# A change to a kernel

A Trainium2 kernel in raw Bass for eight cores. Each change is traced through the code before it is run; then its result is given, and at the end why.

## The inputs

From the reference program:

~~~python
D_MODEL = 1024
BATCH = 8
SEQ = 2048
DEPTH = 1
CHUNK = 128
A_GROUPS = 8
A_GROUP_DIM = D_MODEL // A_GROUPS
A_WIDTH = A_GROUPS * A_GROUP_DIM
B_HEADS = 16
B_HEAD_DIM = D_MODEL // B_HEADS
B_WIDTH = B_HEADS * B_HEAD_DIM
DILATED_PATTERNS = ((128, 1), (512, 4), (2048, 16))
N_BRANCHES = 2
D_FF = 4 * D_MODEL
EPS = 1e-6
IN_SPLITS = (A_WIDTH, 2 * A_WIDTH, 2 * A_WIDTH + B_WIDTH, 2 * A_WIDTH + 2 * B_WIDTH,
             2 * A_WIDTH + 3 * B_WIDTH, 2 * A_WIDTH + 3 * B_WIDTH + D_MODEL)
IN_COLS = 2 * A_WIDTH + 3 * B_WIDTH + N_BRANCHES * D_MODEL
kernel_name = "hybrid_gmlp_dilated_alibi_block"
def setup_inputs(seed: int = 0) -> dict:
    key = jax.random.key(seed)
    ks = jax.random.split(key, 20)
    f32 = jnp.float32
    def nrm(k, shape, scale):
        return jax.random.normal(k, shape, f32) * scale
    def gain(k, n):
        return 1.0 + nrm(k, (DEPTH, n), 0.02)
    return {
        "x": nrm(ks[0], (BATCH, SEQ, D_MODEL), 1.0),
        "norm_mix_pre": gain(ks[1], D_MODEL),
        "w_in": nrm(ks[2], (DEPTH, D_MODEL, IN_COLS), D_MODEL ** -0.5),
        "b_gate": nrm(ks[3], (DEPTH, N_BRANCHES, D_MODEL), 0.02),
        "ln_v_g": gain(ks[4], A_WIDTH),
        "ln_v_b": nrm(ks[5], (DEPTH, A_WIDTH), 0.02),
        "w_s": nrm(ks[6], (DEPTH, A_GROUPS, CHUNK, CHUNK), 0.5 * CHUNK ** -0.5),
        "b_s": 1.0 + nrm(ks[7], (DEPTH, A_GROUPS, CHUNK), 0.02),
        "w_a_proj": nrm(ks[8], (DEPTH, A_WIDTH, D_MODEL), A_WIDTH ** -0.5),
        "w_b_proj": nrm(ks[9], (DEPTH, B_WIDTH, D_MODEL), B_WIDTH ** -0.5),
        "w_out": nrm(ks[10], (DEPTH, D_MODEL, D_MODEL), D_MODEL ** -0.5),
        "norm_mix_post": gain(ks[11], D_MODEL),
        "norm_ffn_pre": gain(ks[12], D_MODEL),
        "w_ff1": nrm(ks[13], (DEPTH, D_MODEL, D_FF), D_MODEL ** -0.5),
        "w_ff2": nrm(ks[14], (DEPTH, D_FF, D_MODEL), D_FF ** -0.5),
        "norm_ffn_post": gain(ks[15], D_MODEL),
    }
~~~

## The kernel

This version passes the check below. Parts that the changes do not touch are left out, as marked.

~~~python
import math
from contextlib import ExitStack
import numpy as np
import ml_dtypes
import concourse.bass as bass
import concourse.mybir as mybir
from concourse.bass_utils import run_bass_kernel_spmd
F32 = mybir.dt.float32
BF16 = mybir.dt.bfloat16
AF = mybir.ActivationFunctionType
ALU = mybir.AluOpType
EPS = 1e-6
SEQ = 2048
DM = 1024
NCORES = 8
NHP = 8
class Key:
    __slots__ = ("name", "ivs", "rows", "lastw", "readers", "over")
    def __init__(self, name, ivs, rows):
        self.name, self.ivs, self.rows = name, ivs, rows
        self.lastw = None
        self.readers = []
        self.over = []
def _overlap(a, b):
    if a.rows[0] >= b.rows[1] or b.rows[0] >= a.rows[1]:
        return False
    i = j = 0
    while i < len(a.ivs) and j < len(b.ivs):
        if a.ivs[i][0] < b.ivs[j][1] and b.ivs[j][0] < a.ivs[i][1]:
            return True
        if a.ivs[i][1] <= b.ivs[j][1]:
            i += 1
        else:
            j += 1
    return False
def _covers(a, b):
    if a.rows[0] > b.rows[0] or a.rows[1] < b.rows[1]:
        return False
    i = 0
    for lo, hi in b.ivs:
        while i < len(a.ivs) and a.ivs[i][1] < hi:
            i += 1
        if i >= len(a.ivs) or a.ivs[i][0] > lo:
            return False
    return True
class Buf:
    def __init__(self, P, name, off, shape, dt):
        self.P, self.name, self.off = P, name, off
        self.shape = list(shape)
        self.es = 4 if dt == F32 else 2
        self.t = P.nc.alloc_sbuf_tensor_at("sb_" + name, [128] + self.shape, dt, offset=P.base + off)
        n = self.es
        for s in shape:
            n *= s
        self.size = n
        assert P.base + off + n <= P.nc.sbuf_usable_end, (name, off, n)
        self.cache = {}
    def __getitem__(self, idx):
        return self.t[idx]
    def key(self, *sel, rows=(0, 128)):
        sel = tuple(sel) + (None,) * (len(self.shape) - len(sel))
        c = (sel, rows)
        k = self.cache.get(c)
        if k is None:
            rng = []
            for s, n in zip(sel, self.shape):
                if s is None:
                    rng.append((0, n))
                elif isinstance(s, int):
                    rng.append((s, s + 1))
                else:
                    rng.append(s)
            strides = [1] * len(self.shape)
            for i in range(len(self.shape) - 2, -1, -1):
                strides[i] = strides[i + 1] * self.shape[i + 1]
            ivs = [(0, 1)]
            for (a, b), st, n in zip(rng, strides, self.shape):
                if (a, b) == (0, n):
                    ivs = [(lo * n, hi * n) for lo, hi in ivs]
                else:
                    ivs = [(x * n + a, x * n + b) for lo, hi in ivs for x in range(lo, hi)]
            merged = []
            for lo, hi in sorted(ivs):
                if merged and merged[-1][1] == lo:
                    merged[-1] = (merged[-1][0], hi)
                else:
                    merged.append((lo, hi))
            k = self.P.mkkey(f"{self.name}{sel}", [(self.off + lo * self.es, self.off + hi * self.es) for lo, hi in merged], rows)
            self.cache[c] = k
        return k
# ... lines 91 to 93 left out
class Plan:
    ENGS = ("pe", "act", "dve", "pool", "sp")
    def __init__(self, nc, es):
        self.nc, self.es = nc, es
        self.base = (nc.sbuf_base + 63) // 64 * 64
        self.ops = []
        self.keys = []
        self.named = {}
        self.chan_last = {}
        self.prio = 0.0
    def mkkey(self, name, ivs, rows=(0, 128)):
        k = Key(name, ivs, rows)
        for o in self.keys:
            if _overlap(k, o):
                k.over.append(o)
                o.over.append(k)
        self.keys.append(k)
        return k
    def nkey(self, name):
        k = self.named.get(name)
        if k is None:
            k = self.named[name] = Key(name, [], (0, 128))
        return k
    def bank(self, b):
        return self.nkey(("bank", b))
    def _add(self, eng, fns, cost, reads, writes, prio, nb=0, chan=None, lat=0.0, name=""):
# ... lines 120 to 122 left out
        o.prio = self.prio if prio is None else prio
        o.preds, o.order, o.succ = set(), set(), []
        isdma = nb > 0
        def need(p, raw):
            if p is None or p is o:
                return
            same = p.eng == eng and p.nb == 0 and not isdma
            if same and eng == "pe":
                o.order.add(p)
            else:
                o.preds.add(p)
# ... lines 134 to 159 left out
    def pe(self, mms, reads, banks, prio=None, name=""):
        cost = 0.0
        fns = []
        for (out, l, r, st, sp, n, slow) in mms:
            cost += max(n / 2400.0 + 0.0025, 0.050) * (0.85 if slow else 1.0)
            fns.append(lambda e, out=out, l=l, r=r, st=st, sp=sp:
                       e.matmul(out, lhsT=l, rhs=r, start=st, stop=sp, skip_group_check=True))
        return self._add("pe", fns, cost, reads, [self.bank(b) for b in banks], prio, lat=0.17, name=name)
    def tr(self, outs_ins, ident, reads, banks, prio=None, name=""):
        fns = [lambda e, a=a, b=b: e.transpose(out=a, in_=b, identity=ident) for a, b in outs_ins]
        return self._add("pe", fns, 0.06 * len(fns), reads, [self.bank(b) for b in banks], prio, lat=0.17, name=name)
    def act(self, fn, n, reads, writes, banks=(), prio=None, name="", acc=False):
        return self._add("act", [fn], (0.45 if acc else 0.23) + n / 1370.0, reads, list(writes) + [self.bank(b) for b in banks], prio, lat=0.02, name=name)
    def dve(self, fn, n, reads, writes, banks=(), prio=None, name="", rate=1):
        return self._add("dve", [fn], 0.1 + n / (870.0 * rate), reads, list(writes) + [self.bank(b) for b in banks], prio,
                         lat=0.04, name=name)
    def pool(self, fn, us, reads, writes, prio=None, name=""):
        return self._add("pool", [fn], us, reads, writes, prio, lat=0.05, name=name)
    def dma(self, q, fns, nbytes, chan, reads, writes, prio=None, name="", after=None, lat=2.0):
        if not isinstance(fns, (list, tuple)):
            fns = [fns]
        cost = (0.45 if q != "pool" else 0.7) * len(fns)
        o = self._add(q, list(fns), cost, reads, writes, prio, nb=nbytes, chan=chan, lat=lat, name=name)
        if after is not None:
            o.preds.add(after)
        return o
    def chain(self, ops):
        for a, b in zip(ops, ops[1:]):
            b.order.add(a)
# ... lines 189 to 252 left out
    def emit(self):
        nc = self.nc
        sems = {e: self.es.enter_context(nc.semaphore("s_" + e)) for e in self.ENGS}
        cnt = {e: 0 for e in self.ENGS}
        ccnt = {}
        for o in self.glob:
            if o.nb:
                c = o.chan
                if c not in sems:
                    sems[c] = self.es.enter_context(nc.semaphore("d_" + str(c)))
# ... lines 263 to 288 left out
        def replay(lst, e):
            for it in lst:
                if it[0] == "w":
                    e.wait_ge(it[1], it[2])
                else:
                    o = it[1]
                    for j, fn in enumerate(o.fns):
                        ins = fn(e)
                        if o.nb:
                            ins.then_inc(it[2], 16)
                        elif j == len(o.fns) - 1:
                            ins.then_inc(it[2], 1)
        with nc.Block() as block:
            @block.tensor
            def _(e):
                replay(lists["pe"], e)
            @block.scalar
            def _(e):
                replay(lists["act"], e)
            @block.vector
            def _(e):
                replay(lists["dve"], e)
            @block.gpsimd
            def _(e):
                replay(lists["pool"], e)
            @block.sync
            def _(e):
                replay(lists["sp"], e)
def build_nc():
    nc = bass.Bass("TRN2", target_bir_lowering=False)
    def din(name, shape, dt=F32):
        return nc.dram_tensor(name, list(shape), dt, kind="ExternalInput").ap()
# ... lines 321 to 336 left out
    out_d = nc.dram_tensor("out", [SEQ, DM], F32, kind="ExternalOutput").ap()
    vscr_d = nc.dram_tensor("v_scr", [4, 4, 128, 4, 384], BF16).ap()
    x1_d = nc.dram_tensor("x1_scr", [16, 128, DM], F32).ap()
    w1b_d = nc.dram_tensor("w1_bf", [16, 128, 2048], BF16).ap()
    w1c_d = nc.dram_tensor("w1_comb", [16, 128, 2048], BF16).ap()
    w2b_d = nc.dram_tensor("w2_bf", [4, 128, 8192], BF16).ap()
    w2c_d = nc.dram_tensor("w2_comb", [4, 128, 8192], BF16).ap()
    es = ExitStack()
    P = Plan(nc, es)
    psall = es.enter_context(nc.psum_tensor("pst", [128, 8, 512], F32))
    def ps(b):
        return psall[:, b, :]
    def psr(b, lo, hi):
        return psall[lo:hi, b, :]
    K = 1024
    def buf(name, off, shape, dt=BF16):
        return Buf(P, name, int(off), shape, dt)
    def toks(ap, i):
        c, a = i // 4, i % 4
        return ap.rearrange("(m r) d -> r m d", r=16)[c + 4 * a]
# ... lines 357 to 366 left out
    QT = [buf(f"QT{i}", (112 + 4 * i) * K, [2048]) for i in range(2)]
    KT = [buf(f"KT{i}", (120 + 4 * i) * K, [2048]) for i in range(2)]
# ... lines 369 to 373 left out
    EB = [buf(f"EB{i}", 160 * K + 2560 * i, [2, 640]) for i in range(2)]
# ... lines 375 to 379 left out
    NX, NXN = 8, 4
# ... lines 381 to 389 left out
    P.prio = -2000.0
# ... lines 391 to 398 left out
    def keep(n):
        return P.pe([(ps(2), warm[:, 0:128], warm[:], True, True, 512, False)] * n, [warm.key()], [2], prio=-3000.0)
    seq, gmm = [keep(6)], []
    for hf in range(2):
        gmm.append(P.pe([(ps(6 + hf), ones1[0:1, :], grow[0:1, 512 * hf:512 * hf + 512], True, True, 2048, False)], [ones1.key(), grow.key()],
                        [6 + hf]))
        P.dve(lambda e, hf=hf: e.tensor_copy(out=gbc[:, 512 * hf:512 * hf + 512], in_=ps(6 + hf)), 512, [],
              [gbc.key((512 * hf, 512 * hf + 512))], [6 + hf])
    def load_wqk(hp, prio, after=None):
        d = hp % 2 if hp < NHP - 1 else 2
        P.dma("pool", lambda e: e.dma_start(out=wqk[d][:].rearrange("p k c -> p (k c)"), in_=wqk_d[hp]), 1e6, f"wqk{d}", [],
              [wqk[d].key()], prio=prio, after=after)
    def load_eb(hp, prio, after=None):
        d = hp % 2
        P.dma("sp", lambda e: e.dma_start(out=EB[d][:].rearrange("p a c -> p (a c)"), in_=eb_d[hp]), 0.33e6, f"eb{d}", [], [EB[d].key()],
              prio=prio, after=after)
    def load_wv(pr, prio, after=None):
        d = pr % 2
        P.dma("pool", lambda e: e.dma_start(out=wvb[d][:].rearrange("p k c -> p (k c)"), in_=wv_d[pr]), 1e6, f"wvb{d}", [],
              [wvb[d].key()], prio=prio, after=after)
    nhalf = buf("nhalf", C0 + 1024, [4], F32)
    P.pool(lambda e: e.memset(nhalf[:], -0.5), 0.3, [], [nhalf.key()], prio=-3000)
    XORD = list(range(16))
# ... lines 422 to 431 left out
        P.pool(lambda e, i=i: e.tensor_scalar(out=stat[:, 16 + i:17 + i], in0=stat[:, i:i + 1], scalar1=1.0 / DM, scalar2=EPS, op0=ALU.mult,
                                              op1=ALU.add), 0.25, [ks], [kr], prio=pr)
        P.pool(lambda e, i=i: e.tensor_tensor(out=stat[:, 16 + i:17 + i], in0=stat[:, 16 + i:17 + i], in1=nhalf[:, 0:1], op=ALU.pow), 0.6,
               [kr, nhalf.key()], [kr], prio=pr)
        P.dve(lambda e, b=b, n=n, i=i: e.scalar_tensor_tensor(out=xn[n % NXN][:], in0=xt[b][:], scalar=stat[:, 16 + i:17 + i], in1=gbc[:],
                                                              op0=ALU.mult, op1=ALU.mult), 1024, [kx, kr, gbc.key()], [kn], prio=pr)
# ... lines 438 to 452 left out
        P.dve(lambda e, i=i: e.memset(stg[i][:, :, :, 64:128], 1.0), 2048, [], [stg[i].key()], prio=-1950 + i)
    T = 100.0
    pctr = [0]
    def pbank():
        pctr[0] += 1
        return 6 + pctr[0] % 2
    k0v = [[P.mkkey(f"KT0_{d}w{w}", [(KT0[d].off + 2 * (128 * b + 32 * w), KT0[d].off + 2 * (128 * b + 32 * w + 32)) for b in range(16)])
            for w in range(4)] for d in range(2)]
    def k0key(d, w):
        return k0v[d][w]
    first = []
    def proj_qk(hp, pos, only=range(8)):
# ... lines 465 to 489 left out
    def proj_v(pr, rng, pos):
        d = pr % 2
        for i2 in rng:
            P.prio = pos(i2)
            bk = pbank()
            mms = []
            for u in range(2):
                i = 2 * i2 + u
                for kc in range(8):
                    mms.append((ps(bk)[:, 256 * u:256 * u + 256], hT[:, kc, 128 * i:128 * i + 128], wvb[d][:, kc, :],
                                kc == 0 and u == 0, kc == 7, 256, False))
            first.append(P.pe(mms, [wvb[d].key(), hTt[2 * i2], hTt[2 * i2 + 1]], [bk]))
            o = stg[d][:, 2 * i2:2 * i2 + 2, :, :].rearrange("p t h (s c) -> p (t h) s c", s=3)[:, :, 0:3:2, :]
            P.dve(lambda e, bk=bk, o=o: e.tensor_copy(out=o, in_=ps(bk).rearrange("p (a s c) -> p a s c", a=4, s=2)), 512, [],
                  [stg[d].key((2 * i2, 2 * i2 + 2))], [bk])
            if i2 % 2 == 1:
                q = i2 // 2
                P.dma("sp", lambda e, q=q: e.dma_start(out=vscr_d[pr, q],
                                                       in_=stg[d][:, 4 * q:4 * q + 4, :, :].rearrange("p t h c -> p t (h c)")),
                      393e3, f"vs{d}_{q}", [stg[d].key((4 * q, 4 * q + 4))], [P.nkey(("vscr", pr, q))])
    def load_v(hp, prio):
        d, pr, hh = hp % 2, hp // 2, hp % 2
        src = vscr_d[pr].rearrange("c m a x -> (c m a) x")[:, 192 * hh:192 * hh + 192]
        rd = [P.nkey(("vscr", pr, q)) for q in range(4)]
        s0 = src.rearrange("(c b q) x -> c q b x", c=4, q=32)
        P.dma("sp", [lambda e, c=c: e.dma_start(out=V0[d][32 * c:32 * c + 32, :, :], in_=s0[c]) for c in range(4)], 786e3, f"v0_{d}", rd,
              [V0[d].key()], prio=prio)
        P.dma("sp", lambda e: e.dma_start(out=V1[d][:], in_=src.rearrange("(b p) x -> p b x", p=128)), 786e3, f"v1_{d}", rd, [V1[d].key()],
              prio=prio + 1)
    NCV = [3, 3, 2, 3, 3, 3, 3, 0]
    conv = []
    for g in range(16):
        conv.append(lambda g=g: P.dma("pool", lambda e: e.dma_start(out=w1b_d[g], in_=w1_d[g]), 1e6, f"cv{g % 2}", [],
                                      [P.nkey(("w1b", g))], after=anchor[0]))
    for h in range(4):
        for q in range(4):
            c = slice(2048 * h, 2048 * h + 2048)
            conv.append(lambda q=q, h=h, c=c: P.dma("pool", lambda e: e.dma_start(out=w2b_d[q][:, c], in_=w2_d[q][:, c]), 1e6, f"cv{q % 2}", [],
                                                    [P.nkey(("w2b", q, h))], after=anchor[0]))
    anchor = [None]
    pctr3 = [0]
    sctr, p0ctr, p12ctr, ectr, lctr = [0], [0], [0], [0], [0]
    def view(buf2, rows):
        return buf2[rows, :].rearrange("p (t m) -> p t m", m=128)
    def s_job(hp, p, blocks, prio):
        d = hp % 2
        P.prio = prio
# ... lines 537 to 539 left out
        for n, blk in enumerate(blocks):
            for hh in range(2):
                rows = slice(64 * hh, 64 * hh + 64)
                kv, qv = view(KT[d], rows), view(QT[d], rows)
                if p == 0:
# ... lines 545 to 547 left out
                    n0, nn = 256 * n, 16 * w
                elif p == 1:
                    c, m = blk
                    kk = KT1[d][rows, 512 * c + 128 * m:512 * c + 128 * m + 128]
# ... lines 552 to 559 left out
        W = n0 + nn
        if p == 2:
            ks = [KT[d].key((512 * (blocks[0] // 4), 512 * (blocks[0] // 4) + 512)), QT[d].key((512 * (blocks[0] // 4), 512 * (blocks[0] // 4) + 512))]
        elif p == 1:
            c = blocks[0][0]
            ks = [KT1[d].key((512 * c, 512 * c + 512)), QT[d].key((512 * c, 512 * c + 512))]
# ... lines 566 to 580 left out
        def mul(o, i0, i1, n):
            P.dve(lambda e: e.tensor_tensor(out=o, in0=i0, in1=i1, op=ALU.mult), n, rk, [pt.key()], rate=2, name="mask")
        if p == 2:
            f = lambda t: t[:, :, :].rearrange("p h (a q) -> p h a q", a=4)
# ... lines 585 to 595 left out
        return pt
    def pv_class(hp, c, p0t, p1t, p2t, prio):
        d, pr, hj = hp % 2, hp // 2, hp % 2
        sd = pr % 2
        bks = (4, 5)
        if hp >= 6:
            r = [(4, 5, 7)[(pctr3[0] + j) % 3] for j in range(2)]
            pctr3[0] += 2
            bks = tuple(r)
        if hp == NHP - 1 and c == 3:
            bks = (0, 1)
        P.prio = prio
        first = [True, True]
        def lhs(V, blk, hh):
            return V[:, blk, 64 * hh:64 * hh + 128]
        def out(hh, a0, an, m0, mn):
            o = ps(bks[hh]).rearrange("p (a m) -> p a m", a=4)
            return o[:, a0:a0 + an, m0:m0 + mn]
        for hs in (((0,), (1,)) if hp >= 6 else ((0, 1),)):
            bk = [bks[hh] for hh in hs]
            for j in range(8):
                mms = []
                for blk in (2 * j, 2 * j + 1):
                    w = 16 if blk < 15 else 8
                    for hh in hs:
                        r = p0t[j][:, hh, 256 * (blk % 2) + 4 * w * c:256 * (blk % 2) + 4 * w * c + 4 * w]
                        mms.append((out(hh, 0, 4, 8 * blk, w), lhs(V0[d], blk, hh), r.rearrange("p (a m) -> p a m", a=4), first[hh], False,
                                    4 * w, False))
                        first[hh] = False
                P.pe(mms, [V0[d].key(), p0t[j].key()], bk, name="pv0")
            for n2 in range(2):
                mms = []
                for m in (2 * n2, 2 * n2 + 1):
                    w = 64 if m < 3 else 32
                    for hh in hs:
                        r = p1t[n2][:, hh, 256 * (m % 2):256 * (m % 2) + 4 * w]
                        mms.append((out(hh, 0, 4, 32 * m, w), lhs(V1[d], 4 * c + m, hh), r.rearrange("p (a m) -> p a m", a=4), False, False,
                                    4 * w, False))
                P.pe(mms, [V1[d].key(), p1t[n2].key()], bk, name="pv1")
            mms = []
            for a in range(4):
                for hh in hs:
                    mms.append((ps(bks[hh])[:, 128 * a:128 * a + 128], stg[sd][:, 4 * c + a, hj, 64 * hh:64 * hh + 128],
                                p2t[:, hh, 128 * a:128 * a + 128], False, a == 3, 128, False))
            anchor[0] = P.pe(mms, [stg[sd].key((4 * c, 4 * c + 4)), p2t.key()], bk, name="pv2")
        P.prio = prio - 20
        lr = Lr[lctr[0] % 2]
        lctr[0] += 1
        for hh in range(2):
            lo = 64 * hh
            P.act(lambda e, hh=hh, lo=lo: e.activation(out=lr[lo:lo + 64, :], in_=psr(bks[hh], 64 - lo, 128 - lo), func=AF.Ln), 512, [],
                  [lr.key(rows=(lo, lo + 64))], [bks[hh]], name="ln")
        P.act(lambda e: e.activation(out=lr[:], in_=lr[:], func=AF.Exp, scale=-1.0), 512, [lr.key()], [lr.key()], name="rexp")
        for hh in range(2):
            lo = 64 * hh
            P.dve(lambda e, hh=hh, lo=lo: e.tensor_tensor(out=ybT[lo:lo + 64, hp, 512 * c:512 * c + 512], in0=psr(bks[hh], lo, lo + 64),
                                                          in1=lr[lo:lo + 64, :], op=ALU.mult), 512, [lr.key()],
                  [ybT.key(hp, (512 * c, 512 * c + 512), rows=(lo, lo + 64))], [bks[hh]], name="norm")
    seq += gmm
    for nm in ("w16 t0 w4 t1 w4 t2 w4 t3 w6 k0 t4 q0 t5 w4 t6 v0 t7 v1 k1 t8 q1 t9 t10 v2 t11 v3 k2 t12 q2 t13 t14 v4 t15 v5 "
               "k3 q3 v6 v7").split():
        n = int(nm[1:])
        if nm[0] == "w":
            seq.append(keep(n))
        elif nm[0] == "t":
            seq.append(trs[n])
        elif nm[0] == "v":
            proj_v(0, [n], lambda i: -1980.0 + 20 * i)
            seq.append(first[-1])
        else:
            proj_qk(0, lambda i, n: -1990.0 + 20 * i, [2 * n + (nm[0] == "q")])
            seq.append(first[-1])
    P.chain(seq)
    load_v(0, -1500.0)
    load_eb(0, -1600.0, gate[9])
    for hp in range(NHP):
        b0 = hp * T
        if hp < NHP - 1:
            load_eb(hp + 1, b0 - 10, anchor[0] or gate[15])
            if hp < NHP - 3:
                load_wqk(hp + 2, b0 + 60)
            elif hp == NHP - 3:
                load_wqk(hp + 2, b0 - 5, anchor[0])
            pv_ = hp // 2 + 1
            if pv_ < 4:
                if hp % 2 == 1 or hp == 0:
                    load_wv(pv_ if hp == 0 else pv_ + 1, b0 + 20, gate[15]) if (hp == 0 or pv_ + 1 < 4) else None
                proj_v(pv_, range(4) if hp % 2 == 0 else range(4, 8), lambda i, b0=b0: b0 - 15 + 15 * (i % 4))
        p0t = [s_job(hp, 0, [2 * j, 2 * j + 1], b0 + j * 5 - 15) for j in range(8)]
        for c in range(4):
            p1t = [s_job(hp, 1, [(c, 2 * n2), (c, 2 * n2 + 1)], b0 + (8 + 3 * c + n2) * 5 - 15) for n2 in range(2)]
            p2t = s_job(hp, 2, [4 * c + a for a in range(4)], b0 + (10 + 3 * c) * 5 - 15)
            pv_class(hp, c, p0t, p1t, p2t, b0 + (11 + 3 * c) * 5)
            if c >= 4 - NCV[hp]:
                P.prio = b0 + (11 + 3 * c) * 5 + 1
                conv.pop(0)()
            if c == 0 and hp < NHP - 1:
                proj_qk(hp + 1, lambda i, n, b0=b0, hp=hp: b0 + (12 if hp < 6 else 7) * i)
                load_v(hp + 1, b0 + (15 if hp % 2 == 0 else 40))
    gc = buf("gc", 64 * K, [16, 1024])
    yaT = buf("yaT", 96 * K, [8, 2048])
    wva = buf("wva", 144 * K, [8, 1024])
    wu = [buf(f"wu{i}", o * K, [8, 128]) for i, o in enumerate((132, 134, 140, 142, 128, 130, 136, 138))]
    Rx = buf("Rx", 160 * K, [8, 512], F32)
    wsTf = buf("wsTf", 176 * K, [1024], F32)
    BS = buf("BS", 180 * K, [1024], F32)
    wsT = buf("wsT", 184 * K, [8, 128])
    maskt = buf("maskt", 186 * K, [128], F32)
    onesf = buf("onesf", 186.5 * K, [128], F32)
    bst = [buf(f"bst{i}", 187 * K + 64 * i, [16], F32) for i in range(4)]
    epsc = buf("epsc", 187.5 * K, [16], F32)
    gv = [buf(f"gv{i}", (188 + 4 * i) * K, [1024], F32) for i in range(2)]
    hTc = [buf(f"hTc{i}", o * K, [8, 128]) for i, o in enumerate((64, 66, 68, 70, 92, 104, 160, 198, 200, 202))]
    tmpm = [buf(f"tmpm{i}", (196 + i) * K, [512]) for i in range(2)]
    M0 = 800.0
    P.prio = M0 - 100
    for q in range(4):
        P.dma("pool", lambda e, q=q: e.dma_start(out=wva[:, 2 * q:2 * q + 2, :].rearrange("p k c -> p (k c)"), in_=wva_d[q]), 1e6, f"wva{q}",
              [], [wva.key((2 * q, 2 * q + 2))], prio=M0 - 180 + q)
    P.dma("sp", lambda e: e.dma_start(out=wsTf[:], in_=wsT_d[:, :]), 0.5e6, "c3", [], [wsTf.key()])
    P.dma("sp", lambda e: e.dma_start(out=maskt[:], in_=mask_d[:, :]), 64e3, "c4", [], [maskt.key()])
    P.dma("sp", lambda e: e.dma_start(out=BS[:], in_=bs_d[0:1, :].partition_broadcast(128)), 0.5e6, "c5", [], [BS.key()])
    P.prio = M0 - 10
    P.dve(lambda e: e.tensor_scalar(out=small[:, bg_c:bg_c + 16], in0=small[:, bg_c:bg_c + 16], scalar1=0.5, scalar2=1.0, op0=ALU.mult,
                                    op1=ALU.mult), 16, [ksm], [ksm])
    P.pool(lambda e: e.memset(epsc[:], -0.5), 0.3, [], [epsc.key()])
    P.pool(lambda e: e.memset(onesf[:], 1.0), 0.3, [], [onesf.key()])
    NRAW = 7
    raw = [buf(f"raw{i}", o * K, [1024], F32) for i, o in enumerate((112, 120, 128, 136, 88, 100, 72))]
    lastexp = [o for o in P.ops if o.name == "rexp"][-1]
    def vbanks(n):
        if n < NRAW:
            return (6, 6)
        return {NRAW: (2, 3)}.get(n, (6, 7))
    def gslot(n):
        return (n + 6) % 16
    for n in range(16):
        P.prio = M0 + 4 * n
        hc = hTc[n if n < 7 else 7 + (n - 7) % 3]
        P.pool(lambda e, n=n, hc=hc: e.tensor_copy(out=hc[:].rearrange("p k (t m) -> p k t m", t=16),
                                                   in_=hT[:].rearrange("p k (t m) -> p k t m", t=16)[:, :, :, 8 * n:8 * n + 8]), 1.3,
               [hT.key()], [hc.key()], prio=M0 + 4 * n - (150 if n < 7 else 10))
        bb = vbanks(n)
        g_, b_ = gv[n % 2], bst[n % 4]
        for hf in range(2):
            P.pe([(ps(bb[hf]), hc[:, kc, :], wva[:, kc, 512 * hf:512 * hf + 512], kc == 0, kc == 7, 512, False) for kc in range(8)],
                 [hc.key(), wva.key()], [bb[hf]], name="va")
            if n < NRAW:
                r_ = raw[n]
                rk = r_.key((512 * hf, 512 * hf + 512))
                P.dve(lambda e, hf=hf, bb=bb, r_=r_: e.tensor_copy(out=r_[:, 512 * hf:512 * hf + 512], in_=ps(bb[hf])), 512, [], [rk], [bb[hf]])
                gl = P.act(lambda e, hf=hf, r_=r_, g_=g_: e.activation(out=g_[:, 512 * hf:512 * hf + 512], in_=r_[:, 512 * hf:512 * hf + 512],
                                                                      func=AF.Gelu_apprx_tanh), 512, [rk],
                           [g_.key((512 * hf, 512 * hf + 512))], name="gelu")
            else:
                gl = P.act(lambda e, hf=hf, bb=bb, g_=g_: e.activation(out=g_[:, 512 * hf:512 * hf + 512], in_=ps(bb[hf]),
                                                                      func=AF.Gelu_apprx_tanh), 512, [],
                           [g_.key((512 * hf, 512 * hf + 512))], [bb[hf]], name="gelu")
            gl.preds.add(lastexp)
            if n < NRAW:
                gl.prio = M0 + 40 + n
            P.dve(lambda e, hf=hf, g_=g_, b_=b_: e.bn_stats(out=b_[:, 6 * hf:6 * hf + 6], in_=g_[:, 512 * hf:512 * hf + 512]), 512,
                  [g_.key((512 * hf, 512 * hf + 512))], [b_.key((6 * hf, 6 * hf + 6))])
        P.dve(lambda e, b_=b_: e.bn_aggr(out=b_[:, 12:14], in_=b_[:, 0:12]), 12, [b_.key((0, 12))], [b_.key((12, 14))])
        P.pool(lambda e, b_=b_: e.tensor_scalar(out=b_[:, 14:15], in0=b_[:, 13:14], scalar1=1.0, scalar2=EPS, op0=ALU.mult, op1=ALU.add),
               0.3, [b_.key((12, 14))], [b_.key((14, 15))])
        P.pool(lambda e, b_=b_: e.tensor_tensor(out=b_[:, 15:16], in0=b_[:, 14:15], in1=epsc[:, 0:1], op=ALU.pow), 0.8,
               [b_.key((14, 15)), epsc.key()], [b_.key((15, 16))])
        P.dve(lambda e, b_=b_: e.scalar_tensor_tensor(out=b_[:, 14:15], in0=b_[:, 12:13], scalar=-1.0, in1=b_[:, 15:16], op0=ALU.mult,
                                                      op1=ALU.mult), 1, [b_.key((12, 16))], [b_.key((14, 15))])
        P.act(lambda e, n=n, g_=g_, b_=b_: e.activation(out=gc[:, gslot(n), :], in_=g_[:], func=AF.Identity, scale=b_[:, 15:16],
                                                        bias=b_[:, 14:15]), 1024, [g_.key(), b_.key((14, 16))], [gc.key(gslot(n))])
    P.prio = M0 + 20
    P.dve(lambda e: e.tensor_tensor(out=wsTf[:].rearrange("p (g t) -> p g t", g=8), in0=wsTf[:].rearrange("p (g t) -> p g t", g=8),
                                    in1=maskt[:].unsqueeze(1).broadcast_to([128, 8, 128]), op=ALU.mult), 1024, [wsTf.key(), maskt.key()],
          [wsTf.key()])
    P.dve(lambda e: e.tensor_copy(out=wsT[:].rearrange("p g t -> p (g t)"), in_=wsTf[:]), 1024, [wsTf.key()], [wsT.key()])
    for hf in range(2):
        P.pe([(ps(4 + hf), onesf[:], wsTf[:, 512 * hf:512 * hf + 512], True, True, 2048, False)], [onesf.key(), wsTf.key()], [4 + hf])
        for gi in range(4):
            g = 4 * hf + gi
            P.dve(lambda e, g=g, gi=gi, hf=hf: e.scalar_tensor_tensor(
                out=BS[:, 128 * g:128 * g + 128], in0=ps(4 + hf)[:, 128 * gi:128 * gi + 128], scalar=small[:, lb_c + g:lb_c + g + 1],
                in1=BS[:, 128 * g:128 * g + 128], op0=ALU.mult, op1=ALU.add), 128, [ksm, BS.key()], [BS.key((128 * g, 128 * g + 128))], [4 + hf],
                prio=M0 + 2)
    for g in range(8):
        o = Rx[:, g, :].rearrange("p (t b m) -> p t b m", t=16, b=4)
        P.dve(lambda e, g=g, o=o: e.tensor_copy(
            out=o, in_=BS[:, 128 * g:128 * g + 128].rearrange("p (t m) -> p t m", t=16).unsqueeze(2).broadcast_to([128, 16, 4, 8])), 512,
            [BS.key((128 * g, 128 * g + 128))], [Rx.key(g)], prio=M0 + 70 + g)
# ... lines 786 to 791 left out
    for g in range(8):
        for w in range(4):
# ... lines 794 to 798 left out
            P.act(lambda e, bk=bk, g=g, w=w: e.activation(out=yaT[:, g, 512 * w:512 * w + 512], in_=ps(bk), func=AF.Gelu_apprx_tanh), 512, [],
                  [yaT.key(g, (512 * w, 512 * w + 512))], [bk])
        anchor[0] = P.ops[-1]
        P.prio = U0 + 10 * g + 4
        conv.pop(0)()
        for n4 in range(4):
# ... lines 805 to 811 left out
            P.dve(lambda e, bk=bk, g=g, tm=tm: e.scalar_tensor_tensor(out=tm[:], in0=ps(bk), scalar=small[:, lg_c + g:lg_c + g + 1],
                                                                      in1=Rx[:, g, :], op0=ALU.mult, op1=ALU.add), 512,
                  [ksm, Rx.key(g)], [tm.key()], [bk])
            y = yv[:, g, :, 32 * n4:32 * n4 + 32]
            P.dve(lambda e, y=y, tm=tm: e.tensor_tensor(out=y, in0=y, in1=tm[:].rearrange("p (t q) -> p t q", t=16), op=ALU.mult), 512,
                  [tm.key(), yaT.key(g)], [yaT.key(g)], rate=2)
    merged = buf("merged", 64 * K, [8, 2048])
# ... lines 819 to 822 left out
    PB = [buf(f"PB{i}", (160 + 8 * i) * K, [8, 512]) for i in range(4)]
# ... lines 824 to 846 left out
    for cb in range(8):
# ... lines 848 to 854 left out
        for w in range(4):
# ... lines 856 to 860 left out
            for j in (0, 1, 3, 2):
# ... lines 862 to 867 left out
                P.pe([(pj, wb[:, j, kc, :], srcs[j][:, kc, 512 * w:512 * w + 512], kc == 0, kc == 7, 512, False) for kc in range(8)],
                     [wb.key(), sk[j]], [bkj[j]], name="g" + str(j))
                s_, m = sg[it % 2], mA[it % 2 if cb < 7 else 0]
                if j < 2:
                    P.act(lambda e, j=j, cb=cb, pj=pj, s_=s_: e.activation(out=s_[j][:], in_=pj, func=AF.Tanh, scale=0.5,
                                                                           bias=small[:, bg_c + 8 * j + cb:bg_c + 8 * j + cb + 1]), 512, [ksm],
                          [s_[j].key()], [bkj[j]], name="tanh")
                elif j == 3:
                    P.dve(lambda e, pj=pj, s_=s_: e.scalar_tensor_tensor(out=s_[1][:], in0=s_[1][:], scalar=1.0, in1=pj, op0=ALU.add,
                                                                         op1=ALU.mult), 512, [s_[1].key()], [s_[1].key()], [bkj[j]])
                else:
                    P.dve(lambda e, pj=pj, s_=s_, m=m: e.scalar_tensor_tensor(out=m[:], in0=s_[0][:], scalar=1.0, in1=pj, op0=ALU.add,
                                                                              op1=ALU.mult), 512, [s_[0].key()], [m.key()], [bkj[j]])
                    anchor[0] = P.ops[-1]
            P.dve(lambda e, cb=cb, w=w, s_=s_, m=m: e.tensor_tensor(out=merged[:, cb, 512 * w:512 * w + 512], in0=m[:], in1=s_[1][:],
                                                                    op=ALU.add), 512, [m.key(), s_[1].key()],
                  [merged.key(cb, (512 * w, 512 * w + 512))])
            prep(it, G0 + 20 * cb + 5 * w - (6 if it else 0), anchor[0])
        if conv:
            P.prio = G0 + 20 * cb + 12
# ... lines 888 to 890 left out
    xn3 = [buf(f"xn3_{i}", o * K, [1024]) for i, o in enumerate((202, 44))]
    gpost = buf("gpost", 184 * K, [1024], F32)
    gpre = buf("gpre", 188 * K, [1024], F32)
    junk3 = buf("junk3", 204 * K, [512])
    NEARLY = 4
# ... lines 896 to 898 left out
    F0 = 1200.0
    P.dma("sp", lambda e: e.dma_start(out=gpost[:], in_=gains_d[1:2, :].partition_broadcast(128)), 512e3, "gpo", [], [gpost.key()],
          prio=F0 - 5)
    P.dma("sp", lambda e: e.dma_start(out=gpre[:], in_=gains_d[2:3, :].partition_broadcast(128)), 512e3, "gpr", [], [gpre.key()],
          prio=F0 - 4)
    h2T = merged
    fgate = {}
    for i in range(16):
        P.prio = F0 + 4 * i if i >= NEARLY else G0 + 140 + 5 * (i + 1) - 2
        early = i < NEARLY
        s_, x_ = st[i % 4], xo[xslot[i]]
        junk5, junk6 = junks[0 if early else 1]
        bb = (0, 1) if i == 6 else ((4, 5), (6, 7))[(i + (i > 6)) % 2]
        kx = x_.key()
        P.dma("sp", lambda e, i=i, x_=x_: e.dma_start(out=x_[:], in_=toks(x_d, i)), 512e3, f"xo{xslot[i]}", [], [kx], prio=P.prio - 8 if not early else G0 + 120 + i)
        km = [merged.key(None, (128 * i, 128 * i + 128))]
        for hf in range(2):
            P.pe([(ps(bb[hf]), merged[:, kc, 128 * i:128 * i + 128], wout[:, kc, 512 * hf:512 * hf + 512], kc == 0, kc == 7, 512, False)
                  for kc in range(8)], km + [wout.key()], [bb[hf]], name="oproj")
            fgate[i] = P.ops[-1]
        pp = psall[:, bb[0]:bb[0] + 2, :].rearrange("p b c -> p (b c)")
        n_, t_ = xn3[0 if early else i % 2], tp[i % 2]
        rstd = lambda src, dst, eps, s_=s_: (
            P.pool(lambda e: e.tensor_scalar(out=s_[:, dst:dst + 1], in0=s_[:, src:src + 1], scalar1=1.0 / DM, scalar2=eps, op0=ALU.mult,
                                             op1=ALU.add), 0.25, [s_.key((src, src + 1))], [s_.key((dst, dst + 1))]),
            P.pool(lambda e: e.tensor_tensor(out=s_[:, dst:dst + 1], in0=s_[:, dst:dst + 1], in1=nhalf[:, 0:1], op=ALU.pow), 0.6,
                   [s_.key((dst, dst + 1)), nhalf.key()], [s_.key((dst, dst + 1))]))
        P.act(lambda e, pp=pp, s_=s_, junk5=junk5: e.activation(out=junk5[:], in_=pp, func=AF.Square, accum_out=s_[:, 0:1]), 1024, [],
              [junk5.key(), s_.key((0, 1))], bb, acc=True)
        rstd(0, 4, 4 * EPS)
        if early:
            P.dve(lambda e, pp=pp, s_=s_: e.scalar_tensor_tensor(out=pp, in0=pp, scalar=s_[:, 4:5], in1=gpost[:], op0=ALU.mult,
                                                                 op1=ALU.mult), 1024, [s_.key((4, 5)), gpost.key()], [], bb)
            P.dve(lambda e, x_=x_, pp=pp: e.tensor_tensor(out=x_[:], in0=pp, in1=x_[:], op=ALU.add), 1024, [kx], [kx], bb)
        else:
            P.dve(lambda e, pp=pp, s_=s_, t_=t_: e.scalar_tensor_tensor(out=t_[:], in0=pp, scalar=s_[:, 4:5], in1=gpost[:], op0=ALU.mult,
                                                                        op1=ALU.mult), 1024, [s_.key((4, 5)), gpost.key()], [t_.key()], bb)
            P.dve(lambda e, x_=x_, t_=t_: e.tensor_tensor(out=x_[:], in0=t_[:], in1=x_[:], op=ALU.add), 1024, [kx, t_.key()], [kx])
        P.dma("sp", lambda e, i=i, x_=x_: e.dma_start(out=x1_d[i], in_=x_[:]), 512e3, f"x1s{xslot[i]}", [kx], [P.nkey(("x1", i))])
        P.act(lambda e, x_=x_, s_=s_, junk6=junk6: e.activation(out=junk6[:], in_=x_[:], func=AF.Square, accum_out=s_[:, 5:6]), 1024, [kx],
              [junk6.key(), s_.key((5, 6))], acc=True)
        rstd(5, 7, EPS)
        P.dve(lambda e, x_=x_, s_=s_, n_=n_: e.scalar_tensor_tensor(out=n_[:], in0=x_[:], scalar=s_[:, 7:8], in1=gpre[:], op0=ALU.mult,
                                                                    op1=ALU.mult), 1024, [kx, s_.key((7, 8)), gpre.key()], [n_.key()])
        bk = 3 if i <= NEARLY else 2 + i % 2
        pbf = ps(bk).bitcast(BF16)
        P.tr([(pbf[:, 128 * kc:128 * kc + 128], n_[:, 128 * kc:128 * kc + 128]) for kc in range(8)], ident[:], [n_.key(), kid], [bk])
        kh = h2T.key(None, (128 * i, 128 * i + 128))
        P.act(lambda e, i=i, pbf=pbf: e.activation(out=h2T[:, :, 128 * i:128 * i + 128], in_=pbf.rearrange("p (k t) -> p k t", k=8),
                                                   func=AF.Copy), 1024, [], [kh], [bk])
    hid = buf("hid", 0, [16, 2, 1024])
    TB = buf("TB", 96 * K, [3, 4, 512])
    S1 = buf("S1", 108 * K, [16, 512])
    gfin = buf("gfin", 124 * K, [1024], F32)
    NRING = 5
    RO = [152, 160, 168, 192, 184]
    r1 = [buf(f"r1_{i}", o * K, [7, 4, 128]) for i, o in enumerate(RO)]
    r2 = [buf(f"r2_{i}", o * K, [8, 512]) for i, o in enumerate(RO)]
    SNO = [144, 146, 148, 150, 128, 130, 132, 134, 136, 138, 140, 142]
    sn = [buf(f"sn{i}", o * K, [512], F32) for i, o in enumerate(SNO)]
    sne = [buf(f"sne{i}", (108 + 2 * i) * K, [512], F32) for i in range(8)]
    NMIX = 6
    xb = [buf(f"xi{i}", (176 + 4 * i) * K, [2, 512], F32) for i in range(2)]
    hx = buf("hx", 64 * K, [8, 2, 512], F32)
    xis = [(f"xh{s}_{j}", (lambda a, s=s, j=j: hx[:, 2 * j + a, s, :]), hx[:, 2 * j:2 * j + 2, s, :], hx.key((2 * j, 2 * j + 2), s),
            [hx.key(2 * j + a, s) for a in range(2)]) for s in range(2) for j in range(4)]
    xis += [(f"xb{j}", (lambda a, j=j: xb[j][:, a, :]), xb[j][:], xb[j].key(), [xb[j].key(a) for a in range(2)]) for j in range(2)]
# ... lines 966 to 968 left out
    P.dma("sp", lambda e: e.dma_start(out=gfin[:], in_=gains_d[3:4, :].partition_broadcast(128)), 512e3, "gfi", [], [gfin.key()], prio=L0 - 10)
    P.dve(lambda e: e.tensor_scalar(out=gfin[:], in0=gfin[:], scalar1=math.sqrt(DM), scalar2=0.0, op0=ALU.mult, op1=ALU.add), 1024, [gfin.key()],
          [gfin.key()], prio=L0 - 4, rate=2)
    ring = [0]
    bset = [0]
    def rslot():
        i = ring[0] % NRING if ring[0] >= NMIX else ring[0] % 4
        ring[0] += 1
        return i
    for s in range(2):
        LS = L0 + 300 * s
        t0 = 1024 * s
        n1, n2 = slice(t0, t0 + 512), slice(t0 + 512, t0 + 1024)
        k1, k2 = (t0, t0 + 512), (t0 + 512, t0 + 1024)
        lo, hi = (0, 4), (4, 8)
        def tt(o, i0, i1, op, rk, wk, prio, n=2048):
            P.dve(lambda e: e.tensor_tensor(out=o, in0=i0, in1=i1, op=op), n, rk, [wk], prio=prio, rate=2, name="comb")
        p = LS - 5 if s else F0 + 4 * 7 + 1.5
        tt(TB[:, 0], h2T[:, 0:4, n2], h2T[:, 0:4, n1], ALU.subtract, [h2T.key(lo, k1), h2T.key(lo, k2)], TB.key(0), p)
        tt(TB[:, 1], h2T[:, 4:8, n2], TB[:, 0], ALU.subtract, [h2T.key(hi, k2), TB.key(0)], TB.key(1), p)
        tt(h2T[:, 0:4, n2], h2T[:, 4:8, n2], h2T[:, 0:4, n2], ALU.subtract, [h2T.key(hi, k2), h2T.key(lo, k2)], h2T.key(lo, k2), p)
        tt(TB[:, 2], h2T[:, 4:8, n1], TB[:, 1], ALU.subtract, [h2T.key(hi, k1), TB.key(1)], TB.key(2), p)
        rhs = {"B11": (lambda kc: h2T[:, kc, n1], h2T.key(lo, k1)), "B21": (lambda kc: h2T[:, 4 + kc, n1], h2T.key(hi, k1)),
               "B22": (lambda kc: h2T[:, 4 + kc, n2], h2T.key(hi, k2)), "T1": (lambda kc: TB[:, 0, kc, :], TB.key(0)),
               "T2": (lambda kc: TB[:, 1, kc, :], TB.key(1)), "T3": (lambda kc: h2T[:, kc, n2], h2T.key(lo, k2)),
               "T4": (lambda kc: TB[:, 2, kc, :], TB.key(2))}
        for g in range(16):
# ... lines 996 to 1008 left out
            def mmp(j, m, r, bk, st, wt=wt, g0=g0, gd=gd):
                f, kr = rhs[r]
                P.prio = g0 + gd * j
                P.pe([(ps(bk), wt[:, m, kc, :], f(kc), st and kc == 0, kc == 3, 512, False) for kc in range(4)], [wt.key(m), kr], [bk], name="ff1")
                P.prio -= 2.0
            def snap(o, bk):
                P.act(lambda e: e.activation(out=o[:], in_=ps(bk), func=AF.Copy), 512, [], [o.key()], [bk], name="snap")
            def evict(h, nn, a, bk):
                P.dve(lambda e, g=g: e.tensor_tensor(out=hid[:, g, h, 512 * nn:512 * nn + 512], in0=ps(bk), in1=a[:], op=ALU.add), 512, [a.key()],
                      [hid.key(g, h, (512 * nn, 512 * nn + 512))], [bk])
            def relu(h, c0, c1):
                P.dve(lambda e, g=g: e.tensor_scalar(out=hid[:, g, h, c0:c1], in0=hid[:, g, h, c0:c1], scalar1=0.0, scalar2=0.0, op0=ALU.max,
                                                     op1=ALU.max), c1 - c0, [hid.key(g, h, (c0, c1))], [hid.key(g, h, (c0, c1))], rate=4)
            def square(h, c0, c1):
                P.dve(lambda e, g=g: e.tensor_tensor(out=hid[:, g, h, c0:c1], in0=hid[:, g, h, c0:c1], in1=hid[:, g, h, c0:c1], op=ALU.mult),
                      c1 - c0, [hid.key(g, h, (c0, c1))], [hid.key(g, h, (c0, c1))], rate=2)
            mmp(0, 0, "B11", ba, True)
# ... lines 1026 to 1053 left out
        A = {"A11": lambda g, c: hid[:, g, 0, c], "A12": lambda g, c: hid[:, g, 1, c], "A22": lambda g, c: hid[:, g, 1, 512 + c.start:512 + c.stop],
             "S3": lambda g, c: hid[:, g, 0, 512 + c.start:512 + c.stop], "S": lambda g, c: S1[:, g, c]}
        def akey(nm, gk, p):
            c, d = (128 * p, 128 * p + 128), (512 + 128 * p, 640 + 128 * p)
            return {"A11": lambda: hid.key(gk, 0, c), "A12": lambda: hid.key(gk, 1, c), "A22": lambda: hid.key(gk, 1, d),
                    "S3": lambda: hid.key(gk, 0, d), "S": lambda: S1.key(gk, c)}[nm]()
        s1, u2, u3 = sn[0:4], sn[4:8], sn[8:12]
        st_ = {}
        for o, (nm, src, q, bank0, start) in enumerate((("A11", "b", 1, 0, True), ("A12", "b", 2, 4, True), ("S", "c", 0, 4, True),
# ... lines 1063 to 1065 left out
            for h in range(2):
                rs = rslot()
                wt = r2[rs]
                sl.append(wt)
                hc = slice(4096 * h, 4096 * h + 4096)
                srcd = w2b_d if src == "b" else w2c_d
                rk = [P.nkey(("w2b", q, 2 * h + i)) for i in range(2)] if src == "b" else [P.nkey(("w2c", 8 * h + i)) for i in range(8)]
                P.dma("sp", lambda e, wt=wt, srcd=srcd, q=q, hc=hc: e.dma_start(out=wt[:].rearrange("p g c -> p (g c)"), in_=srcd[q][:, hc]), 1.05e6,
                      f"rg{rs}a", rk, [wt.key()], prio=F2 + 16 * o + 8 * h - 60)
            order = [(h, p) for h in range(2) for p in range(4)] if o < 5 + (s == 0) else [(h, p) for p in range(4) for h in range(2)]
            for h, p in order:
# ... lines 1077 to 1092 left out
                def snp(d, bk=bk):
                    P.act(lambda e: e.activation(out=d[:], in_=ps(bk), func=AF.Copy), 512, [], [d.key()], [bk], name="snap")
                def acc(d, bk):
                    P.dve(lambda e: e.tensor_tensor(out=d[:], in0=ps(bk), in1=d[:], op=ALU.add), 512, [d.key()], [d.key()], [bk])
                def sq(src, col, rk, bks, sp_=sp_):
                    P.act(lambda e: e.activation(out=junk4[:], in_=src, func=AF.Square, accum_out=sp_[:, col:col + 1]), 512, rk,
                          [junk4.key(), sp_.key((col, col + 1))], bks, acc=True)
                def fin(i, halves, c0, sp_=sp_):
# ... lines 1101 to 1109 left out
                    for hf, (src, k, bks) in enumerate(halves):
                        hs = slice(512 * hf, 512 * hf + 512)
                        P.dve(lambda e, src=src, hf=hf, xh=xh: e.scalar_tensor_tensor(out=xh(hf), in0=src, scalar=sp_[:, c0 + 3:c0 + 4], in1=xh(hf),
                                                                                      op0=ALU.mult, op1=ALU.add), 512, [rk, kh[hf]] + k, [kh[hf]], bks)
                        if s:
                            P.dma(oq, lambda e, i=i, xh=xh, hf=hf, hs=hs: e.dma_start(out=toks(out_d, i)[:, hs], in_=xh(hf)), 256e3, xc + f"s{hf}",
# ... lines 1116 to 1119 left out
                def gain(src, hf, k, bks=()):
                    P.dve(lambda e: e.tensor_tensor(out=src, in0=src, in1=gfin[:, 512 * hf:512 * hf + 512], op=ALU.mult), 512, k + [gfin.key()], k, bks)
                if o == 0:
                    snp(s1[p])
# ... lines 1124 to 1148 left out
_CACHE = {}
def _tokens():
    t, m = np.meshgrid(np.arange(16), np.arange(128), indexing="ij")
    return 16 * m + (t // 4) + 4 * (t % 4)
# ... lines 1153 to 1180 left out
def kernel(x, norm_mix_pre, w_in, b_gate, ln_v_g, ln_v_b, w_s, b_s, w_a_proj, w_b_proj, w_out,
# ... lines 1182 to 1187 left out
    U, VA, Q, KK, VB, GA, GB = [win[:, 1024 * j:1024 * j + 1024] for j in range(7)]
    def pk(w):
        return w.reshape(8, 128, w.shape[1]).transpose(1, 0, 2)
# ... lines 1191 to 1222 left out
~~~

## The check

Each version is built for the chip and then run in the instruction-level simulator with its race detector on. The run must end, and the outputs must be finite and agree with the reference within bounds. A version can fail by a data race, a semaphore race, a deadlock, NaN or inf, wrong values, a read of memory that it has not written, or a refusal by the build. The simulator fills memory that was never written with NaN and refuses most reads of bytes that still belong to an earlier tile.

## Change 1, to the kernel above

~~~diff
--- before.py
+++ after.py
@@ -674,8 +674,8 @@
             load_eb(hp + 1, b0 - 10, anchor[0] or gate[15])
             if hp < NHP - 3:
                 load_wqk(hp + 2, b0 + 60)
-            elif hp == NHP - 3:
-                load_wqk(hp + 2, b0 - 5, anchor[0])
+            elif hp == NHP - 4:
+                load_wqk(hp + 3, b0 - 5, anchor[0])
             pv_ = hp // 2 + 1
             if pv_ < 4:
                 if hp % 2 == 1 or hp == 0:
@@ -720,7 +720,7 @@
                                     op1=ALU.mult), 16, [ksm], [ksm])
     P.pool(lambda e: e.memset(epsc[:], -0.5), 0.3, [], [epsc.key()])
     P.pool(lambda e: e.memset(onesf[:], 1.0), 0.3, [], [onesf.key()])
-    NRAW = 7
+    NRAW = 6
     raw = [buf(f"raw{i}", o * K, [1024], F32) for i, o in enumerate((112, 120, 128, 136, 88, 100, 72))]
     lastexp = [o for o in P.ops if o.name == "rexp"][-1]
     def vbanks(n):
@@ -731,7 +731,7 @@
         return (n + 6) % 16
     for n in range(16):
         P.prio = M0 + 4 * n
-        hc = hTc[n if n < 7 else 7 + (n - 7) % 3]
+        hc = hTc[n if n < 6 else 6 + (n - 6) % 4]
         P.pool(lambda e, n=n, hc=hc: e.tensor_copy(out=hc[:].rearrange("p k (t m) -> p k t m", t=16),
                                                    in_=hT[:].rearrange("p k (t m) -> p k t m", t=16)[:, :, :, 8 * n:8 * n + 8]), 1.3,
                [hT.key()], [hc.key()], prio=M0 + 4 * n - (150 if n < 7 else 10))
@@ -932,7 +932,7 @@
             P.dve(lambda e, x_=x_, pp=pp: e.tensor_tensor(out=x_[:], in0=pp, in1=x_[:], op=ALU.add), 1024, [kx], [kx], bb)
         else:
             P.dve(lambda e, pp=pp, s_=s_, t_=t_: e.scalar_tensor_tensor(out=t_[:], in0=pp, scalar=s_[:, 4:5], in1=gpost[:], op0=ALU.mult,
-                                                                        op1=ALU.mult), 1024, [s_.key((4, 5)), gpost.key()], [t_.key()], bb)
+                                                                        op1=ALU.mult), 1024, [s_.key((4, 5)), gpost.key()], [t_.key()], bb, prio=P.prio - 5)
             P.dve(lambda e, x_=x_, t_=t_: e.tensor_tensor(out=x_[:], in0=t_[:], in1=x_[:], op=ALU.add), 1024, [kx, t_.key()], [kx])
         P.dma("sp", lambda e, i=i, x_=x_: e.dma_start(out=x1_d[i], in_=x_[:]), 512e3, f"x1s{xslot[i]}", [kx], [P.nkey(("x1", i))])
         P.act(lambda e, x_=x_, s_=s_, junk6=junk6: e.activation(out=junk6[:], in_=x_[:], func=AF.Square, accum_out=s_[:, 5:6]), 1024, [kx],
~~~

### Trace

1. The diff, hunk by hunk.
 - Hunk 1: the second branch of the weight load in the `hp` loop becomes `elif hp == NHP - 4: load_wqk(hp + 3, b0 - 5, anchor[0])`. It touches buffers `wqk[0..2]`, channels `wqk0..wqk2`, and which head pairs get weights.
 - Hunk 2: `NRAW` goes from 7 to 6. It touches `raw[6]`, `vbanks(6)`, and the PSUM source of the gelu at n=6.
 - Hunk 3: the `hTc` rotation becomes `n if n < 6 else 6 + (n - 6) % 4`, touching `hTc[6..9]`.
 - Hunk 4: one `P.dve` in the out-projection loop gets `prio=P.prio - 5`.

2. Hunk 1, run by hand with NHP = 8. The outer guard `if hp < NHP - 1` admits hp 0..6. The first test, `if hp < NHP - 3`, is hp < 5.
 - hp=0 loads wqk for 2, hp=1 for 3, hp=2 for 4, hp=3 for 5.
 - hp=4: 4 < 5 holds, so `load_wqk(6, b0 + 60)` runs and the `elif` is not evaluated.
 - hp=5: the first test fails, and `hp == 4` fails as well. Nothing is loaded.
 - hp=6: nothing is loaded.
 The new branch needs hp == 4, which the first test always takes, so it is dead code. Before the change hp=5 issued `load_wqk(7, ...)`.

3. Could some other line load pair 7? The initial loads are in left-out lines, but every load of pair h+2 in the passing code comes from this loop, and 7 came only from the removed branch. In `load_wqk`, `d = hp % 2 if hp < NHP - 1 else 2`, so `wqk[2]` is selected only for hp = 7. No printed line writes `wqk[2]` any more under that name.

4. Is pair 7 still consumed? `if c == 0 and hp < NHP - 1: proj_qk(hp + 1, ...)` at hp=6 calls `proj_qk(7, ...)`. Its body is left out. The passing code DMAs pair 7's weights to `wqk[2]` alone, so a correct projection for pair 7 has to read that buffer. Its matmuls now read 4 KiB per partition ([8,256] bf16, by the sizes) that this load never filled.

5. Does the missing DMA hang something? Waits follow recorded operations: `need(p, raw)` starts with `if p is None or p is o: return`. A reader without a writer gets no predecessor from that key, and no wait for channel `wqk2` is formed by a printed line. Overlapping keys may still supply ordering against older users of the bytes. Neither a deadlock nor a refusal follows from the printed lines.

6. What do the bytes of `wqk[2]` hold? Its offset is in left-out lines. If no earlier buffer used the place, the fill is NaN. If it lies over an fp32 buffer such as an `xt` slot, the low half of each fp32 word, read as bf16, has an all-ones exponent about once in 256, so NaN or inf is all but sure among 128 × 2048 values. The bytes of an old bf16 tenant would be finite. A matmul contracts over all partitions, so if the read is let through, a bad weight spreads to a column of Q or K for every token; the exponentials, the `Ln` and the norm would then carry it into `ybT[:, 7]` and the output.

7. Hunk 2. For n=6, `vbanks(6)` now returns (2, 3), and n=7 falls to (6, 7). The `else` branch makes gelu read `ps(bb[hf])` with `[bb[hf]]` as a bank key, so the bank's users remain recorded; `gl.preds.add(lastexp)` still holds. `raw` has seven entries and indices 0..5 are used. `gslot(6)` = 12 puts the result at 88 KiB, over `raw[4]`; n=4's gelu reads that raw earlier in program order, and both have byte-interval keys via `_overlap`. This closes.

8. Hunk 3. n=5 → 5, n=6 → 6, n=9 → 9, n=10 → 6, n=15 → 7; all are below 10. `hTc[6]` is at 160 KiB, inside `Rx` (160–176 KiB). Could `Rx` be written while n=14 still reads `hTc[6]`? The Rx copies are recorded after the loop with `[Rx.key(g)]`, and `mkkey` appends the overlap to both keys, so the write is visible to the tracker against the va matmul of n=14. The tracker's remaining lines are left out; nothing printed shows a hole.

9. Hunk 4. The `P.dve` signature accepts `prio`, and `_add` uses it for `o.prio`. Reads, writes and banks `bb` are unchanged, so dependencies stay and only the queue choice may move. No operand changes.

10. Weighing: hunks 2 to 4 hold up by their keys. Hunk 1 leaves pair 7 without its Q/K weights on every schedule. The forecast is a failure with NaN or inf coming from `wqk[2]`; a flagged unwritten read is the alternative.

Verdict before the run: it produces NaN or inf (chance of passing: 4 in 100).

### Result

The version read memory that it had not written, or went out of bounds.

~~~text
RuntimeError: Attempt to read data for sbuf tensor sb_wqk2_64 (id: 27) accessed memory that's uninitialized
~~~

## Trying a fix

Step 2 found it: at hp=4 the `elif hp == NHP - 4` sits behind a test that already holds. The message's `sb_wqk2_64` is `wqk[2]`, pair 7's buffer, read without its load. A repair must issue both the pair 6 and the pair 7 load at hp=4.

~~~diff
--- before.py
+++ after.py
@@ -675,5 +675,5 @@
             if hp < NHP - 3:
                 load_wqk(hp + 2, b0 + 60)
-            elif hp == NHP - 4:
+            if hp == NHP - 4:
                 load_wqk(hp + 3, b0 - 5, anchor[0])
             pv_ = hp // 2 + 1
~~~

At hp=4 both tests now hold, so pairs 6 and 7 are loaded into `wqk[0]` and `wqk[2]` on separate channels, before `proj_qk(7, ...)` is recorded at hp=6. The new risk is the earlier write of `wqk[2]`: a left-out buffer over its bytes might still be rewritten during hp=4. The other hunks, hidden by this failure so far, keep their keys and bank records. A pass is likely. Chance of passing: 88 in 100.

The patched version passed the check.

The run confirms that pair 7's load was what the failing version lacked, and the patched version, which was not run on a chip, passes. The patch cures the fault: hp=4 now issues both loads. It gives up no part of the change. The text before the run says that a repair must issue both loads at hp=4, which is too strict: the old branch at hp=5 also gave pair 7 its load. Both loads are needed at hp=4 only to keep the earlier load that the change asks for. The doubt about a left-out buffer over `wqk[2]` did not come true in this run. Hunks 2 to 4 passed only together with the rest, so none is proven alone.

## Why change 1 failed

The deciding rule is the check's stated refusal of a read of memory that was not written. The body of `proj_qk` is left out, so which matmul made the read is likely, not shown. The original kernel was protected by `elif hp == NHP - 3: load_wqk(hp + 2, b0 - 5, anchor[0])`, whose condition the first test does not cover.

A chip would be harmed too (not run): by the code nothing delivers pair 7's Q/K weights, so head pair 7 would be computed from whatever bytes lie there.

The trace in hindsight. Steps 2 and 3 decided it and hold, but the predicted symptom was wrong. Step 10 is false in "The forecast is a failure with NaN or inf coming from `wqk[2]`": the simulator stopped at the read itself, which that step listed only as an alternative. Steps 3, 4 and 6 rested on left-out lines (initial loads, the body of `proj_qk`, the offset of `wqk[2]`); the message confirms that the buffer is read and counts as unwritten. Step 5's doubt is settled as far as the run reached that read: the build did not refuse. The pass of the patched version agrees with steps 7 to 9 that hunks 2 to 4 bring no fault that this check finds.

To carry over. When a change moves the condition of a branch that loads a buffer, run every loop trip through the whole chain and check that each consumed index still has a load. If the buffer holds a plain matmul's weights and then has no writer, expect this simulator to stop at the read itself, before any NaN reaches an output.
